# A change to a kernel

A Trainium2 kernel in raw Bass. Each change is traced through the code before it is run; then its result is given, and at the end why.

## The inputs

From the reference program:

~~~python
D_MODEL = 4096
BATCH = 1
SEQ = 256
DEPTH = 1
HEAD_DIM = 128
N_SB_HEADS = 16
N_DIL_HEADS = 16
SB_WIDTH = N_SB_HEADS * HEAD_DIM
DIL_WIDTH = N_DIL_HEADS * HEAD_DIM
MIX_WIDTH = SB_WIDTH + DIL_WIDTH
SPLIT_SIZES = (SB_WIDTH, SB_WIDTH, SB_WIDTH, SB_WIDTH, DIL_WIDTH, DIL_WIDTH, DIL_WIDTH, DIL_WIDTH)
IN_COLS = sum(SPLIT_SIZES)
SPLIT_POINTS = tuple(sum(SPLIT_SIZES[:i + 1]) for i in range(len(SPLIT_SIZES) - 1))
Q_BLOCK = 128
DIL_PAIRS = ((128, 1), (512, 4), (2048, 16))
ALIBI_MAX_BIAS = 8.0
EPS = 1e-6
kernel_name = 'hybrid_stickbreak_dilated_block'
_drawn_inputs = setup_inputs
def setup_inputs(seed: int = 0) -> dict:
    key = jax.random.key(seed)
    ks = jax.random.split(key, 10)
    x = jax.random.normal(ks[0], (BATCH, SEQ, D_MODEL), jnp.float32)
    c = jax.random.normal(ks[1], (BATCH, D_MODEL), jnp.float32)
    w_ada = jax.random.normal(ks[2], (DEPTH, D_MODEL, 3 * D_MODEL), jnp.float32) * D_MODEL ** -0.5
    b_ada = 0.01 * jax.random.normal(ks[3], (DEPTH, 3 * D_MODEL), jnp.float32)
    g_norm = 1.0 + 0.1 * jax.random.normal(ks[4], (DEPTH, D_MODEL), jnp.float32)
    w_in = jax.random.normal(ks[5], (DEPTH, D_MODEL, IN_COLS), jnp.float32) * D_MODEL ** -0.5
    g_sb = 1.0 + 0.1 * jax.random.normal(ks[6], (DEPTH, SB_WIDTH), jnp.float32)
    g_dil = 1.0 + 0.1 * jax.random.normal(ks[7], (DEPTH, DIL_WIDTH), jnp.float32)
    w_out = jax.random.normal(ks[8], (DEPTH, MIX_WIDTH, D_MODEL), jnp.float32) * MIX_WIDTH ** -0.5
    g_final = 1.0 + 0.1 * jax.random.normal(ks[9], (D_MODEL,), jnp.float32)
    return {'x': x, 'c': c, 'w_ada': w_ada, 'b_ada': b_ada, 'g_norm': g_norm,
            'w_in': w_in, 'g_sb': g_sb, 'g_dil': g_dil, 'w_out': w_out, 'g_final': g_final}
def setup_inputs(seed=0):
    import zlib
    import numpy as np
    out = dict(_drawn_inputs(seed))
    spreads = {}
    factors = {'b_ada': 4.867}
    for name, (base, spread) in spreads.items():
        noise = np.random.default_rng([zlib.crc32(name.encode()), seed]).standard_normal(out[name].shape)
        drawn = base * np.exp(spread * noise) if base else spread * noise
        out[name] = jnp.asarray(drawn.astype(out[name].dtype))
    for name, factor in factors.items():
        out[name] = (out[name] * factor).astype(out[name].dtype)
    return out
~~~

## The kernel

This version passes the check below. Parts that the changes do not touch are left out, as marked.

~~~python
from contextlib import ExitStack
import numpy as np
import concourse.bass as bass
from concourse import mybir
F32 = mybir.dt.float32
F32R = mybir.dt.float32r
BF16 = mybir.dt.bfloat16
I32 = mybir.dt.int32
ALU = mybir.AluOpType
ACT = mybir.ActivationFunctionType
AX = mybir.AxisListType
P = 128
S = 256
SB = S // P
D = 4096
KC = D // P
HEADS = 32
SB_HEADS = 16
HG = 4
# ... lines 20 to 49 stand in the diff
VW = P + 1
EPS = 1e-6
INV_SQRT_D = float(P) ** -0.5
# ... lines 53 to 63 stand in the diff
    x_rows = x.rearrange("o (s p) d -> p (o s) d", p=P)
    out_rows = out.rearrange("o (s p) d -> p (o s) d", p=P)
    ada_rows = w_ada.rearrange("l (k p) e -> (l k) p e", p=P)
    ada_tiles = w_ada.rearrange("l (t k p) e -> (l t) p k e", p=P, k=TK)
    in_tiles = w_in.rearrange("l (t k p) e -> (l t) p k e", p=P, k=TK)
    out_tiles = w_out.rearrange("l (t k p) e -> (l t) p k e", p=P, k=TK)
    with ExitStack() as ctx:
        def sb(name, shape, dt=F32):
            return ctx.enter_context(nc.sbuf_tensor(name, shape, dt))
        def sem(name):
            return ctx.enter_context(nc.semaphore(name))
        act_split = sb("act_split", [P, KC, 2 * S], F32R)
        act_t = sb("act_t", [P, KC, S])
        xnew = act_t[:, :, :].rearrange("p k s -> p (k s)").rearrange("p (s d) -> p s d", s=SB)
        ring = sb("ring", [P, RING, TILE])
        w_hi = sb("w_hi", [P, 2, TK, GW], F32R)
        w_lo = sb("w_lo", [P, 2, TK, GW], F32R)
        ada_acc = sb("ada_acc", [P, D])
        mod_acc = ada_acc[:, :].rearrange("p (j kk a e) -> p j kk a e", j=2, kk=2, a=2)
# ... lines 83 to 90 stand in the diff
        v_ones = sb("v_ones", [P, SB, HG, VW])
        attn = sb("attn", [P, 2 * HG * KEYS + 2 * KEYS + 2 * (KEYS + 2)])
        probs = attn[:, 0:HG * KEYS].rearrange("p (j c) -> p j c", j=HG)
        probs_t = attn[:, HG * KEYS:2 * HG * KEYS].rearrange("p (j c) -> p j c", j=HG)
        at = 2 * HG * KEYS
# ... lines 96 to 101 stand in the diff
        pos_n = scratch[:, KEYS:2 * KEYS].bitcast(I32)
        tmp = [scratch[:, (2 + i) * KEYS:(3 + i) * KEYS] for i in range(4)]
# ... lines 104 to 129 left out
        acc = ctx.enter_context(nc.psum_tensor("acc", [P, 4, 512], F32))
        att = ctx.enter_context(nc.psum_tensor("att", [P, 4, 512], F32))
        raw_ready = [sem(f"raw_ready{i}") for i in range(RING)]
        ring_used = sem("ring_used")
        hi_ready = sem("hi_ready")
# ... lines 135 to 143 stand in the diff
        x_ready = sem("x_ready")
        ident_ready = sem("ident_ready")
        zeroed = sem("zeroed")
# ... lines 147 to 157 left out
        mod_summed = sem("mod_summed")
# ... lines 159 to 162 left out
        ones_set = sem("ones_set")
# ... lines 164 to 188 left out
        scaled_v = sem("scaled_v")
        scaled_s = sem("scaled_s")
# ... lines 191 to 211 stand in the diff
            def tile(slot, src):
                sp.dma_start(ring[:, slot, :].rearrange("p (k e) -> p k e", k=TK), src).then_inc(raw_ready[slot], 16)
            def gate(slot, k, half):
# ... lines 215 to 253 stand in the diff
                            ng += 1
                        else:
# ... lines 256 to 262 left out
            def out_piece(v):
                sp.dma_start(g_final_row[:, :], g_final[bass.ds(v * GW, GW)].rearrange("(o e) -> o e", o=1)
                             .to_broadcast([P, GW])).then_inc(xg_ready, 16)
                sp.wait_ge(split_lo, 2 * TPU)
# ... lines 267 to 273 stand in the diff
                        if not isinstance(v, int) or v > 1:
                            sp.wait_ge(gained, v * SB - SB)
# ... lines 276 to 290 left out
        def _(pool):
            pool.memset(ident[:, :], 0.0).then_inc(ident_ready, 1)
            pool.wait_ge(ident_ready, 1)
            pool.affine_select(out=ident[:, :], in_=ident[:, :], compare_op=ALU.not_equal, fill=1.0, base=0,
                               pattern=[[-1, P]], channel_multiplier=1).then_inc(ident_ready, 1)
# ... lines 296 to 302 stand in the diff
            pool.memset(minus_half[:, :, :], -0.5).then_inc(ident_ready, 1)
            pool.wait_ge(ident_ready, 3)
            for s in range(SB):
# ... lines 306 to 312 left out
                pool.tensor_scalar(diag[:, :], ident[:, :], x_sum[:, s:s + 1], None, ALU.mult).then_inc(x_stat, 1)
            def act_lo(i, n):
                pool.wait_ge(split_hi, n + 1)
                pool.tensor_tensor(act_split[:, bass.ds(i * TK, TK), S:2 * S], act_t[:, bass.ds(i * TK, TK), :],
# ... lines 317 to 328 stand in the diff
            with pool.Fori(0, GROUPS - 1) as g:
# ... lines 330 to 337 left out
        def _(act):
# ... lines 339 to 359 left out
            def hi(slot, m, m1):
                act.activation(w_hi[:, m1, :, :].rearrange("p k e -> p (k e)"), ring[:, slot, :], ACT.Copy).then_inc(hi_ready, 1)
# ... lines 362 to 381 left out
            def take(g, t):
                if t < 2:
                    dst = (q_t, k_t)[t]
                    for j in range(HG):
# ... lines 386 to 395 stand in the diff
            def y_hi(i):
                if i == 0:
                    act.wait_ge(acc_done, OUT_ACC)
# ... lines 399 to 417 left out
            def y_job(G, j):
                act.wait_ge(y_turned, G * HG + j // 2 * 2 + 2)
                act.activation(act_t[:, bass.ds(G * HG + j, 1), :].rearrange("p o s -> p (o s)"),
                               att[:, j // 2, (j % 2) * S:(j % 2 + 1) * S], ACT.Copy,
                               scale=vec_t[:, bass.ds(G * HG + j + 2 * KC, 1)]).then_inc(y_taken, 1)
            def job(G, stick, t, n):
                if t == 0 and n < HG:
                    probs_job(G, stick, n)
# ... lines 426 to 472 stand in the diff
                    for i in range(TPU):
                        if t or i:
                            split(g, wide, t, i)
                        if t and i == 0:
                            take(g, t - 1)
# ... lines 478 to 484 stand in the diff
                group(g, False, False)
            G = GROUPS - 1
# ... lines 487 to 500 left out
            def gate_copy(v, par):
                act.wait_ge(gate_ready, v + 1)
                act.wait_ge(acc_taken, v * SB + OUT_ACC - SB)
                act.activation(gate_row[:, par, :], att[:, 2 + par, :], ACT.Copy).then_inc(gate_copied, 1)
# ... lines 505 to 511 stand in the diff
                    out_split(v, i)
# ... lines 513 to 527 left out
        def _(dve):
# ... lines 529 to 573 left out
            def lo(slot, par):
                dve.tensor_tensor(w_lo[:, par, :, :].rearrange("p k e -> p (k e)"), ring[:, slot, :],
                                  w_hi[:, par, :, :].rearrange("p k e -> p (k e)").bitcast(F32), ALU.subtract).then_inc(ring_used, 1)
            def modulate(j):
                dve.wait_ge(mod_summed, j + 1)
                dve.tensor_tensor(mod_t[:, :, :], att[:, 3, 0:2 * TK].rearrange("p (a k) -> p a k", a=2),
                                  bias_t[:, bass.ds(j, 1), :, :].rearrange("p o a k -> p (o a) k"), ALU.add).then_inc(mod_ready, 1)
                dve.wait_ge(mod_ready, j * 2 + 1)
                dve.scalar_tensor_tensor(mul_t[:, :], mod_t[:, 1, :], 1.0, vec_t[:, bass.ds(j * TK + KC, TK)],
                                         ALU.add, ALU.mult).then_inc(mod_ready, 1)
                dve.wait_ge(mod_ready, j * 2 + 2)
                for k in range(TK):
                    chunk = act_t[:, bass.ds(j * TK + k, 1), :].rearrange("p o s -> p (o s)")
                    ins = dve.tensor_scalar(chunk, chunk, mul_t[:, k:k + 1], mod_t[:, 0, k:k + 1], ALU.mult, ALU.add)
# ... lines 588 to 623 stand in the diff
            phase(PHASES - 1, 1)
            modulate(PHASES - 1)
            def gate_tile(slot, k, half):
                cols = ada_acc[:, half * (D // 2):(half + 1) * (D // 2)]
                dve.scalar_tensor_tensor(cols, ring[:, slot, :], c_t[:, bass.ds(k, 1)], cols, ALU.mult, ALU.add).then_inc(ring_used, 1)
# ... lines 629 to 647 stand in the diff
                                  ALU.mult).then_inc(acc_taken, 1)
# ... lines 649 to 670 stand in the diff
                gate_tile(n % RING, g * first[0] + first[1] + i // 2, i % 2)
            def take(g, t):
                if t < 2:
                    dst = (q_t, k_t)[t]
                    for j in range(HG):
                        dve.wait_ge(cross_ready, g * (2 * HG) + t * HG + j + 1 - 2 * HG)
                        if t == 0:
                            dve.scalar_tensor_tensor(dst[:, j, :], acc[:, j, 0:S], INV_SQRT_D, dst[:, j, :],
# ... lines 679 to 692 stand in the diff
                    dve.tensor_tensor_scan(left[:, j % 2, 0:P][:, ::-1], keep[:, j % 2, 0:P][:, ::-1],
                                           stop_mask[:, 0:P][:, ::-1], 1.0, ALU.mult, ALU.max)
                    dve.tensor_tensor_scan(left[:, j % 2, P + 1:KEYS + 1][:, ::-1], keep[:, j % 2, P:KEYS][:, ::-1],
                                           stop_mask[:, P:KEYS][:, ::-1], 1.0, ALU.mult, ALU.max).then_inc(left_ready, 1)
# ... lines 697 to 712 left out
            def variance_job(G, stick):
# ... lines 714 to 722 left out
                dve.scalar_tensor_tensor(den_sq[:, :, :], dens[:, :, :], EPS, dens[:, :, :], ALU.mult, ALU.mult).then_inc(den_step, 1)
                dve.wait_ge(den_step, n + 2)
                dve.scalar_tensor_tensor(sums[:, :, :], sums[:, :, :], 1.0 / P, den_sq[:, :, :], ALU.mult, ALU.add).then_inc(var_ready, 1)
            def norm_job(G, j):
# ... lines 727 to 734 stand in the diff
                    probs_job(G, stick, n)
# ... lines 736 to 742 left out
            def group(g, wide, stick):
                G = g - 1
                for t in range(UNITS):
                    m = 0
                    for i in range(TPU):
                        if t or i:
                            split(g, wide, t, i)
                        if t and i == 0:
# ... lines 751 to 761 stand in the diff
                group(g, False, False)
            G = GROUPS - 1
# ... lines 764 to 818 left out
        def _(pe):
# ... lines 820 to 846 left out
            def rows_tile(i, w, last, bank):
                for kk in range(TK):
                    k = i * TK + kk
                    for s in range(SB):
                        a_hi = act_split[:, k, s * P:(s + 1) * P]
                        a_lo = act_split[:, k, S + s * P:S + (s + 1) * P]
                        pe.matmul(acc[:, bank + s, :], a_hi, w_hi[:, w, kk, :], start=(k == 0), stop=False)
                        pe.matmul(acc[:, bank + s, :], a_hi, w_lo[:, w, kk, :], start=False, stop=False)
                        mm = pe.matmul(acc[:, bank + s, :], a_lo, w_hi[:, w, kk, :], start=False, stop=(k == KC - 1))
                        if last and kk == TK - 1:
                            mm.then_inc(acc_done, 1)
                if not last:
                    mm.then_inc(tile_done, 1)
            def packed_tile(i, w, first_bank, last):
                for kk in range(TK):
                    k = i * TK + kk
                    for e in range(HG):
                        dst = acc[:, first_bank + e // 2, (e % 2) * S:(e % 2 + 1) * S]
                        w_h, w_l = (a[:, w, kk, e * P:(e + 1) * P] for a in (w_hi, w_lo))
                        pe.matmul(dst, w_h, act_split[:, k, 0:S], start=(k == 0 and e % 2 == 0), stop=False, skip_group_check=True)
                        pe.matmul(dst, w_h, act_split[:, k, S:2 * S], start=False, stop=False, skip_group_check=True)
                        mm = pe.matmul(dst, w_l, act_split[:, k, 0:S], start=False, stop=(k == KC - 1), skip_group_check=True)
                        if last and kk == TK - 1 and e % 2 == 1:
                            mm.then_inc(acc_done, 1)
# ... lines 871 to 908 stand in the diff
                            mm = pe.matmul(att[:, 3, a * TK + k:a * TK + k + 1], mod_acc[:, j % 2, kk, a, k * P:(k + 1) * P],
                                           ones[:, 0:1], start=(kk == 0), stop=(kk == 1))
# ... lines 911 to 941 stand in the diff
                for j in range(HG):
                    pe.matmul(att[:, j, 0:P], q_t[:, j, 0:P], k_t[:, j, 0:P], start=True, stop=True)
                    pe.matmul(att[:, j, P:KEYS], q_t[:, j, P:S], k_t[:, j, :], start=True, stop=True).then_inc(scores_ready, 1)
# ... lines 945 to 959 left out
            def turn_y(G):
                pe.wait_ge(y_normed, G * HG + HG)
                for j in range(HG):
                    for s in range(SB):
                        mm = pe.transpose(att[:, j // 2, (j % 2) * S + s * P:(j % 2) * S + (s + 1) * P], y_nat[:, j, s, :], ident[:, :])
                    mm.then_inc(y_turned, 1)
            def group(g, wide, stick):
                unit(g, wide, 0)
                turn_probs(g - 1, stick)
# ... lines 969 to 976 stand in the diff
            with pe.Fori(1, WIDE_GROUPS) as g:
                group(g, True, True)
            with pe.Fori(WIDE_GROUPS, GROUPS) as g:
# ... lines 980 to 986 stand in the diff
                    if first and i == 5:
                        values(G)
                    if i == TPU - 1:
                        if first:
                            turn_y(G)
# ... lines 992 to 998 stand in the diff
            out_unit(0, 0, first=True)
# ... lines 1000 to 1018 left out
~~~

## The check

Each version is built for the chip and then run in the instruction-level simulator with its race detector on. The run must end, and the outputs must be finite and agree with the reference within bounds. A version can fail by a data race, a semaphore race, a deadlock, NaN or inf, wrong values, a read of memory that it has not written, or a refusal by the build. The simulator fills memory that was never written with NaN and refuses most reads of bytes that still belong to an earlier tile.

## Change 1, to the kernel above

~~~diff
--- before.py
+++ after.py
@@ -20,30 +20,40 @@
 GW = HG * P
 GROUPS = HEADS // HG
 SB_GROUPS = SB_HEADS // HG
-UNITS = 4
+PARTS = 4
+UNITS = 3
 TK = 4
 TPU = KC // TK
 TILE = TK * GW
 RING = 4
 PHASES = D // GW
 ADA_TILES = 2 * TPU
+ORDER = [("z", G) for G in range(GROUPS)] + [("q", 0), ("k", 0), ("v", 0)]
+NZ = GROUPS
+PHASE = "a" * (ADA_TILES - len(ORDER) + 1) + "w" + "aw" * (len(ORDER) - 1)
+LAST = "wwwwgwwgwwgwwgw"
+assert PHASE.count("a") == ADA_TILES and PHASE.count("w") == LAST.count("w") == len(ORDER)
+assert len(PHASE) % RING == len(LAST) % RING == RING - 1
 FIRST_ENTRIES = ADA_TILES
-PHASE_ENTRIES = ADA_TILES + UNITS
-LAST_BASE = FIRST_ENTRIES + (PHASES - 1) * PHASE_ENTRIES
-ORDER = [0, 3, 1, 2]
-LAST = ["w", "w", "g", "w", "g", "w", "g", "g"]
-WIDE, NARROW = [3, 7, 10], [4]
+PHASE_USES = len(PHASE)
+LAST_BASE = FIRST_ENTRIES + (PHASES - 1) * (PHASE_USES + 1)
+LAST_USES = FIRST_ENTRIES + (PHASES - 1) * PHASE_USES
+SKIPPED = PHASES
+WIDE = [[2, 5, 8, 11], [2, 5, 8, 11], [2, 5, 8, 11]]
+NARROW = [[3, 8], [4], [4]]
 WIDE_GROUPS = SB_GROUPS + 1
 OUT_UNITS = D // GW
-WIDE_ENTRIES = UNITS * (TPU + len(WIDE))
-NARROW_ENTRIES = UNITS * (TPU + len(NARROW))
-PROJ_BASE = LAST_BASE + len(LAST)
+WIDE_GATES = sum(len(u) for u in WIDE)
+NARROW_GATES = sum(len(u) for u in NARROW)
+WIDE_ENTRIES = UNITS * TPU + WIDE_GATES
+NARROW_ENTRIES = UNITS * TPU + NARROW_GATES
+PROJ_BASE = LAST_BASE + len(LAST) + 1
 NARROW_BASE = PROJ_BASE + (WIDE_GROUPS - 1) * WIDE_ENTRIES
 OUT_BASE = NARROW_BASE + (GROUPS - WIDE_GROUPS) * NARROW_ENTRIES
-assert all(n % RING == 0 for n in (FIRST_ENTRIES, PHASE_ENTRIES, WIDE_ENTRIES, NARROW_ENTRIES, PROJ_BASE))
+assert all(n % RING == 0 for n in (FIRST_ENTRIES, LAST_BASE, WIDE_ENTRIES, NARROW_ENTRIES, PROJ_BASE))
 GATE_LAST = LAST.count("g") // 2
-GATE_WIDE = UNITS * len(WIDE) // 2
-GATE_NARROW = UNITS * len(NARROW) // 2
+GATE_WIDE = WIDE_GATES // 2
+GATE_NARROW = NARROW_GATES // 2
 GATE_BASE_NARROW = GATE_LAST + (WIDE_GROUPS - 1) * GATE_WIDE
 assert GATE_BASE_NARROW + (GROUPS - WIDE_GROUPS) * GATE_NARROW == KC
 KEYS = 3 * P
@@ -53,11 +63,12 @@
 SLOPES = [2.0 ** (-8.0 * (h + 1) / (HEADS - SB_HEADS)) for h in range(HEADS - SB_HEADS)]
 MASKED = -1.0e30
 WINDOW = 128
-ACC_PER_GROUP = 2 * HG + 2 * SB
-ACC_AT = [0, HG, 2 * HG, 2 * HG + SB]
+ACC_PER_GROUP = 2 * HG + SB
+ACC_AT = [0, HG, 2 * HG]
 ACC_FIRST = 2 * 3
 OUT_ACC = ACC_FIRST + (GROUPS - 1) * ACC_PER_GROUP
 TILES_FIRST = 3 * (TPU - 1)
+W_FIRST = TPU * len(ORDER)
 OUT_TILES = TILES_FIRST + (GROUPS - 1) * UNITS * (TPU - 1)
 MASK_STEPS = 14
 def build(nc, x, c, w_ada, b_ada, g_norm, w_in, g_sb, g_dil, w_out, g_final, out):
@@ -83,8 +94,7 @@
         heads_in = sb("heads_in", [P, 4, HG * S])
         q_t = heads_in[:, 0, :].rearrange("p (j s) -> p j s", j=HG)
         k_t = heads_in[:, 1, :].rearrange("p (j s) -> p j s", j=HG)
-        z_gate = heads_in[:, 2, :].rearrange("p (s e) -> p s e", s=SB)
-        z_sigma = heads_in[:, 3, :].rearrange("p (s e) -> p s e", s=SB)
+        squares = heads_in[:, 2, :].rearrange("p (s e) -> p s e", s=SB)
         y_nat = heads_in[:, 3, :].rearrange("p (j s d) -> p j s d", j=HG, s=SB)
         gate_row = heads_in[:, 0, :].rearrange("p (a e) -> p a e", a=2)
         res = heads_in[:, 1, :].rearrange("p (s e) -> p s e", s=SB)
@@ -96,6 +106,9 @@
         keep = attn[:, at:at + 2 * KEYS].rearrange("p (a c) -> p a c", a=2)
         at += 2 * KEYS
         left = attn[:, at:at + 2 * (KEYS + 2)].rearrange("p (a c) -> p a c", a=2)
+        z_sums = [heads_in[:, n, :] for n in (0, 1, 3)] + [
+            attn[:, n * HG * S:(n + 1) * HG * S] for n in range(4)] + [heads_in[:, 2, :]]
+        z_part = v_ones
         x_half = attn[:, 0:D]
         scratch = act_t[:, :, :].rearrange("p k s -> p (k s)")
         pos_t = scratch[:, 0:KEYS].bitcast(I32)
@@ -135,9 +148,11 @@
         tile_done = sem("tile_done")
         z_part_done = sem("z_part_done")
         z_part_taken = sem("z_part_taken")
+        z_summed = sem("z_summed")
+        sigma_ready = sem("sigma_ready")
+        z_ready = sem("z_ready")
         acc_done = sem("acc_done")
         cross_ready = sem("cross_ready")
-        sigma_ready = sem("sigma_ready")
         acc_taken = sem("acc_taken")
         vec_ready = sem("vec_ready")
         gate_seeded = sem("gate_seeded")
@@ -191,21 +206,35 @@
         out_done = sem("out_done")
         def acc_before(g, t):
             return g * ACC_PER_GROUP + ACC_AT[t] + ACC_FIRST - ACC_PER_GROUP
-        def gates_at(wide):
-            return WIDE if wide else NARROW
+        def gates_at(wide, t):
+            return (WIDE if wide else NARROW)[t]
+        def unit_entry(wide, t):
+            return sum(TPU + len(gates_at(wide, u)) for u in range(t))
         def weight_entry(wide, t, i):
-            per = TPU + len(gates_at(wide))
-            return t * per + [e for e in range(per) if e not in gates_at(wide)][i]
-        def group_base(g, wide):
+            return unit_entry(wide, t) + [e for e in range(2 * TPU) if e not in gates_at(wide, t)][i]
+        def group_uses(g, wide):
             if wide:
-                return g * WIDE_ENTRIES + PROJ_BASE - WIDE_ENTRIES
-            return g * NARROW_ENTRIES + NARROW_BASE - WIDE_GROUPS * NARROW_ENTRIES
+                return g * WIDE_ENTRIES + PROJ_BASE - SKIPPED - WIDE_ENTRIES
+            return g * NARROW_ENTRIES + NARROW_BASE - SKIPPED - WIDE_GROUPS * NARROW_ENTRIES
+        def freed(e):
+            return e - RING + 1 + (e < RING - 1)
+        def landed(n, skipped=SKIPPED):
+            return 16 * (n // RING + 1 - (skipped if n % RING == RING - 1 else 0))
+        def phase_wait(eng, j, e):
+            per = (PHASE_USES + 1) // RING - (e % RING == RING - 1)
+            eng.wait_ge(raw_ready[e % RING], j * (16 * per) + landed(FIRST_ENTRIES + e, 0) - 16 * per)
+        def last_wait(eng, e):
+            eng.wait_ge(raw_ready[e % RING], landed(LAST_BASE + e, PHASES - 1))
         def entry_wait(eng, g, wide, n):
             per, base = (WIDE_ENTRIES, PROJ_BASE - WIDE_ENTRIES) if wide else (
                 NARROW_ENTRIES, NARROW_BASE - WIDE_GROUPS * NARROW_ENTRIES)
-            eng.wait_ge(raw_ready[n % RING], g * (16 * per // RING) + 16 * (base // RING + n // RING + 1))
+            eng.wait_ge(raw_ready[n % RING], g * (16 * per // RING) + landed(base + n))
         def out_entry_wait(eng, v, e):
-            eng.wait_ge(raw_ready[e % RING], v * (16 * TPU // RING) + 16 * (OUT_BASE // RING + e // RING + 1))
+            eng.wait_ge(raw_ready[e % RING], v * (16 * TPU // RING) + landed(OUT_BASE + e))
+        def positions(kind, entries):
+            return [e for e, k in enumerate(entries) if k == kind]
+        def z_set(u):
+            return act_t[:, u * TK:(u + 1) * TK, :].rearrange("p k s -> p (k s)")
         block = ctx.enter_context(nc.Block())
         @block.sync
         def _(sp):
@@ -215,39 +244,39 @@
                 lo = 2 * D + half * (D // 2)
                 sp.dma_start(ring[:, slot, :], ada_rows[k, :, lo:lo + D // 2]).then_inc(raw_ready[slot], 16)
             def in_col(g_part, g_rest, t):
-                return g_part * (UNITS * SB_HEADS * P) + g_rest * GW + t * SB_HEADS * P
+                return g_part * (PARTS * SB_HEADS * P) + g_rest * GW + t * SB_HEADS * P
             for n in range(ADA_TILES):
                 if n >= RING:
                     sp.wait_ge(ring_used, n - RING + 1)
                 tile(n % RING, ada_tiles[n // 2, :, :, n % 2 * D:n % 2 * D + GW])
+            def order_col(r):
+                name, G = ORDER[r]
+                return in_col(G // SB_GROUPS, G % SB_GROUPS, "qkvz".index(name))
             with sp.Fori(1, PHASES) as j:
-                for r in range(UNITS):
-                    for a in range(TK + 1):
-                        e = r * (TK + 1) + a
-                        sp.wait_ge(ring_used, j * PHASE_ENTRIES + FIRST_ENTRIES - PHASE_ENTRIES + e - RING + 1)
-                        if a < TK:
-                            n = r * TK + a
-                            tile(e % RING, ada_tiles[n // 2, :, :, bass.ds(j * GW + n % 2 * D, GW)])
-                        else:
-                            tile(e % RING, in_tiles[j - 1, :, :, in_col(0, 0, ORDER[r]):in_col(0, 0, ORDER[r]) + GW])
-            nw = ng = 0
+                for e, kind in enumerate(PHASE):
+                    sp.wait_ge(ring_used, j * PHASE_USES + FIRST_ENTRIES - PHASE_USES + freed(e))
+                    if kind == "a":
+                        n = positions("a", PHASE).index(e)
+                        tile(e % RING, ada_tiles[n // 2, :, :, bass.ds(j * GW + n % 2 * D, GW)])
+                    else:
+                        col = order_col(positions("w", PHASE).index(e))
+                        tile(e % RING, in_tiles[j - 1, :, :, col:col + GW])
             for e, kind in enumerate(LAST):
-                sp.wait_ge(ring_used, LAST_BASE + e - RING + 1)
+                sp.wait_ge(ring_used, LAST_USES + freed(e))
                 if kind == "w":
-                    tile(e % RING, in_tiles[TPU - 1, :, :, in_col(0, 0, ORDER[nw]):in_col(0, 0, ORDER[nw]) + GW])
-                    nw += 1
+                    col = order_col(positions("w", LAST).index(e))
+                    tile(e % RING, in_tiles[TPU - 1, :, :, col:col + GW])
                 else:
-                    gate(e % RING, ng // 2, ng % 2)
-                    ng += 1
+                    n = positions("g", LAST).index(e)
+                    gate(e % RING, n // 2, n % 2)
             def group(g, wide, part, rest):
                 ng = 0
                 for t in range(UNITS):
-                    per = TPU + len(gates_at(wide))
                     i = 0
-                    for e in range(per):
-                        n = t * per + e
-                        sp.wait_ge(ring_used, group_base(g, wide) + n - RING + 1)
-                        if e in gates_at(wide):
+                    for e in range(TPU + len(gates_at(wide, t))):
+                        n = unit_entry(wide, t) + e
+                        sp.wait_ge(ring_used, group_uses(g, wide) + freed(n))
+                        if e in gates_at(wide, t):
                             first = (GATE_WIDE, GATE_LAST - GATE_WIDE) if wide else (
                                 GATE_NARROW, GATE_BASE_NARROW - WIDE_GROUPS * GATE_NARROW)
                             gate(n % RING, g * first[0] + first[1] + ng // 2, ng % 2)
@@ -267,7 +296,7 @@
                 sp.dma_start(xnew[:, :, bass.ds(v * GW, GW)], x_rows[:, :, bass.ds(v * GW, GW)]).then_inc(xg_ready, 16)
             def out_unit(v, first=False):
                 for e in range(TPU):
-                    sp.wait_ge(ring_used, v * TPU + OUT_BASE + e - RING + 1)
+                    sp.wait_ge(ring_used, v * TPU + OUT_BASE - SKIPPED + e - RING + 1)
                     sp.dma_start(ring[:, e % RING, :].rearrange("p (k e) -> p k e", k=TK),
                                  out_tiles[e, :, :, bass.ds(v * GW, GW)]).then_inc(raw_ready[e % RING], 16)
                     if e == 0 and not first:
@@ -296,7 +325,6 @@
             for a, dq in ((0, 0), (1, P), (2, 0)):
                 pool.iota(pos_t[:, a * P:(a + 1) * P], pattern=[[1, P]], base=dq, channel_multiplier=-1)
                 pool.iota(pos_n[:, a * P:(a + 1) * P], pattern=[[-1, P]], base=dq, channel_multiplier=1).then_inc(pos_ready, 1)
-            pool.memset(z_gate, 0.0).then_inc(zeroed, 1)
             pool.memset(ones[:, :], 1.0)
             for h, s in enumerate(SLOPES):
                 pool.memset(slope[:, h:h + 1], s)
@@ -317,12 +345,41 @@
                                    act_split[:, bass.ds(i * TK, TK), 0:S].bitcast(F32), ALU.subtract).then_inc(split_lo, 1)
             pool.wait_ge(x_turned, 2 * TPU)
             pool.memset(v_ones[:, :, :, P:VW], 1.0)
+            pool.memset(attn[:, 0:4 * HG * S], 0.0)
+            pool.memset(heads_in[:, :, :], 0.0).then_inc(zeroed, 1)
+            def z_adds(j, u):
+                for s in range(SB):
+                    n = (u - NZ) * SB + s + 1
+                    pool.wait_ge(z_part_taken, j * (NZ * SB) + n)
+                    if isinstance(j, int) and j == 1:
+                        pool.wait_ge(zeroed, 1)
+                    else:
+                        pool.wait_ge(z_summed, (j - 1) * (NZ * SB) + n)
+                    total = z_sums[u][:, s * GW:(s + 1) * GW]
+                    dst = z_set(u)[:, s * GW:(s + 1) * GW] if isinstance(j, int) and j == PHASES else total
+                    pool.tensor_tensor(dst.rearrange("p (j e) -> p j e", j=HG), z_part[:, s, :, 0:P],
+                                       total.rearrange("p (j e) -> p j e", j=HG), ALU.add).then_inc(z_summed, 1)
+            def z_silu(u):
+                pool.wait_ge(sigma_ready, u + 1)
+                pool.tensor_tensor(z_set(u), z_set(u), z_sums[u], ALU.mult).then_inc(z_ready, 1)
+            act_lo(0, 0)
+            for u in range(NZ):
+                z_adds(1, u)
+            with pool.Fori(2, PHASES) as j:
+                act_lo(j - 1, j - 1)
+                for u in range(NZ):
+                    z_adds(j, u)
+            act_lo(PHASES - 1, PHASES - 1)
+            pool.wait_ge(mod_summed, PHASES)
+            pool.memset(ada_acc[:, :], 0.0).then_inc(zeroed, 1)
+            for u in range(NZ):
+                z_adds(PHASES, u)
+                if u:
+                    z_silu(u - 1)
+            z_silu(NZ - 1)
+            pool.wait_ge(z_ready, NZ)
             pool.memset(left[:, :, P:P + 1], 1.0)
             pool.memset(left[:, :, KEYS + 1:KEYS + 2], 1.0).then_inc(ones_set, 1)
-            with pool.Fori(0, PHASES) as j:
-                act_lo(j, j)
-            pool.wait_ge(mod_summed, PHASES)
-            pool.memset(ada_acc[:, :], 0.0).then_inc(zeroed, 1)
             def group_rstd(g):
                 pool.wait_ge(var_ready, g + 1)
                 pool.tensor_tensor(rstd[:, :, :], sums[:, :, :], minus_half[:, :, :], ALU.pow).then_inc(rstd_ready, 1)
@@ -386,10 +443,6 @@
                         act.wait_ge(acc_done, acc_before(g, t) + j + 1)
                         act.activation(dst[:, j, :], acc[:, j, S:2 * S], ACT.Copy,
                                        scale=(INV_SQRT_D, 1.0)[t]).then_inc(cross_ready, 1)
-                elif t == 3:
-                    for s in range(SB):
-                        act.wait_ge(acc_done, acc_before(g, t) + s + 1)
-                        act.activation(z_gate[:, s, :], acc[:, 2 + s, :], ACT.Sigmoid).then_inc(sigma_ready, 1)
             def h_hi(j):
                 act.wait_ge(h_ready, j + 1)
                 act.activation(act_split[:, bass.ds(j * TK, TK), 0:S], act_t[:, bass.ds(j * TK, TK), :], ACT.Copy).then_inc(split_hi, 1)
@@ -426,47 +479,57 @@
                 elif t == 2 and n < 2:
                     square_job(G, 2 * n)
                     square_job(G, 2 * n + 1)
-                elif t == 3 and n < HG:
-                    y_job(G, n)
-            def phase_split(j, r):
-                m = r % 2
-                if r == 0 and (not isinstance(j, int) or j > 1):
-                    act.wait_ge(tile_done, j * 3 - 4)
-                elif r == 1 and (not isinstance(j, int) or j > 1):
-                    act.wait_ge(tile_done, j * 3 - 3)
-                elif r == 2 and not (isinstance(j, int) and j == PHASES):
-                    act.wait_ge(tile_done, j * 3 - 2)
-                elif r == 2:
-                    act.wait_ge(acc_done, 2)
-                elif r == 3:
-                    act.wait_ge(z_part_done, j * SB)
-                if isinstance(j, int) and j == PHASES:
-                    n = [e for e, kind in enumerate(LAST) if kind == "w"][r]
-                    act.wait_ge(raw_ready[n % RING], 16 * ((LAST_BASE + n) // RING + 1))
-                    hi(n % RING, r, m)
+                elif t == 2 and n == TPU - 2:
+                    for h in range(HG):
+                        y_job(G, h)
+            def multiplied(j, r):
+                if r < NZ:
+                    act.wait_ge(z_part_done, j * (NZ * SB) + (r + 1 - NZ) * SB)
+                elif isinstance(j, int) and j == PHASES:
+                    act.wait_ge(acc_done, (r - NZ + 1) * 2)
                 else:
-                    e = r * (TK + 1) + TK
-                    act.wait_ge(raw_ready[e % RING], j * (16 * PHASE_ENTRIES // RING)
-                                + 16 * ((FIRST_ENTRIES - PHASE_ENTRIES + e) // RING + 1))
-                    hi(e % RING, r, m)
-            h_hi(0)
-            for r in range(UNITS):
-                phase_split(1, r)
-            with act.Fori(2, PHASES) as j:
+                    act.wait_ge(tile_done, j * 3 + r - NZ + 1 - 3)
+            def z_take(j, u, s):
+                n = (u - NZ) * SB + s + 1
+                act.wait_ge(z_part_done, j * (NZ * SB) + n)
+                if not isinstance(j, int) or j > 1 or u:
+                    act.wait_ge(z_summed, j * (NZ * SB) + n - SB)
+                act.activation(z_part[:, s, :, 0:P], att[:, 2 + s, :].rearrange("p (j e) -> p j e", j=HG),
+                               ACT.Copy).then_inc(z_part_taken, 1)
+            def phase(j, par):
                 h_hi(j - 1)
-                for r in range(UNITS):
-                    phase_split(j, r)
-            h_hi(PHASES - 1)
+                for r in range(len(ORDER)):
+                    if 0 <= r - 2 < NZ:
+                        z_take(j, r - 2, 0)
+                    if r >= 2:
+                        multiplied(j, r - 2)
+                    elif not isinstance(j, int) or j > 1:
+                        multiplied(j - 1, len(ORDER) + r - 2)
+                    if isinstance(j, int) and j == PHASES:
+                        e = positions("w", LAST)[r]
+                        last_wait(act, e)
+                    else:
+                        e = positions("w", PHASE)[r]
+                        phase_wait(act, j, e)
+                    hi(e % RING, r, (r + 1 + par) % 2)
+                    if 0 <= r - 2 < NZ:
+                        z_take(j, r - 2, 1)
+                    if isinstance(j, int) and j == PHASES and 0 <= r - 3 < NZ:
+                        z_sigma(r - 3)
+            def z_sigma(u):
+                act.wait_ge(z_summed, (NZ * (PHASES - 1) + u + 1) * SB)
+                act.activation(z_sums[u], z_set(u), ACT.Sigmoid).then_inc(sigma_ready, 1)
+            phase(1, 1)
+            with act.Fori(1, PHASES // 2) as i:
+                phase(i * 2, 0)
+                phase(i * 2 + 1, 1)
             act.wait_ge(zeroed, 2)
             act.dma_start(ada_acc[0:1, :], b_ada[:, 2 * D:3 * D]).then_inc(gate_seeded, 16)
-            for r in range(UNITS):
-                phase_split(PHASES, r)
+            phase(PHASES, 0)
             act.wait_ge(acc_done, 4)
-            act.wait_ge(raw_ready[0], 16 * (PROJ_BASE // RING + 1))
+            act.wait_ge(raw_ready[0], landed(PROJ_BASE))
             hi(0, 0, 0)
-            act.wait_ge(z_part_taken, SB * TPU)
-            for s in range(SB):
-                act.activation(z_sigma[:, s, :], z_gate[:, s, :], ACT.Sigmoid).then_inc(sigma_ready, 1)
+            act.wait_ge(ones_set, 1)
             def group(g, wide, stick):
                 G = g - 1
                 for t in range(UNITS):
@@ -478,7 +541,6 @@
                         if i >= 1:
                             job(G, stick, t, i - 1)
                 split(g, wide, 0, 0, ahead=True)
-                take(g, 3)
             with act.Fori(1, WIDE_GROUPS) as g:
                 group(g, True, True)
             with act.Fori(WIDE_GROUPS, GROUPS) as g:
@@ -505,7 +567,7 @@
             def square_res(v):
                 for s in range(SB):
                     act.wait_ge(res_ready, v * SB + s + 1)
-                    act.activation(z_gate[:, s, :], res[:, s, :], ACT.Square,
+                    act.activation(squares[:, s, :], res[:, s, :], ACT.Square,
                                    accum_out=out_sums[:, s, bass.ds(v, 1)]).then_inc(res_squared, 1)
             def out_unit(v, par):
                 for i in range(TPU):
@@ -588,36 +650,30 @@
                 ins.then_inc(h_ready, 1)
             def split(g, wide, t, i, ahead=False):
                 m = UNITS * TPU if ahead else t * TPU + i
-                dve.wait_ge(hi_ready, g * (UNITS * TPU) + m + 1)
+                dve.wait_ge(hi_ready, g * (UNITS * TPU) + W_FIRST - UNITS * TPU + m + 1)
                 n = (WIDE_ENTRIES if wide else NARROW_ENTRIES) if ahead else weight_entry(wide, t, i)
                 lo(n % RING, i % 2)
-            def z_part(j):
-                for s in range(SB):
-                    dve.wait_ge(z_part_done, j * SB + s + 1 - SB)
-                    dve.tensor_tensor(z_gate[:, s, :], att[:, 2 + s, :], z_gate[:, s, :], ALU.add).then_inc(z_part_taken, 1)
             for n in range(ADA_TILES):
                 dve.wait_ge(raw_ready[n % RING], 16 * (n // RING + 1))
                 if n >= 2:
                     dve.wait_ge(ring_used, n - 1)
                 ada(n % RING, 0, 0, n)
             dve.wait_ge(x_copied, 2 * TPU)
-            dve.wait_ge(zeroed, 1)
             def phase(j, par):
-                for r in range(UNITS):
-                    for a in range(TK):
-                        e = r * (TK + 1) + a
-                        n = r * TK + a
-                        dve.wait_ge(raw_ready[e % RING], j * (16 * PHASE_ENTRIES // RING)
-                                    + 16 * ((FIRST_ENTRIES - PHASE_ENTRIES + e) // RING + 1))
+                n = r = 0
+                for e, kind in enumerate(PHASE):
+                    if kind == "a":
+                        phase_wait(dve, j, e)
                         if n >= 2:
-                            dve.wait_ge(ring_used, j * PHASE_ENTRIES + FIRST_ENTRIES - PHASE_ENTRIES + e - 1)
+                            dve.wait_ge(ring_used, j * PHASE_USES + FIRST_ENTRIES - PHASE_USES + e - 1)
                         ada(e % RING, j, par, n)
-                    if r == 0:
-                        modulate(j - 1)
-                    dve.wait_ge(hi_ready, j * UNITS + r + 1 - UNITS)
-                    lo((r * (TK + 1) + TK) % RING, r % 2)
-                    if r == 2:
-                        z_part(j)
+                        n += 1
+                        if n == 4:
+                            modulate(j - 1)
+                    else:
+                        dve.wait_ge(hi_ready, j * len(ORDER) + r + 1 - len(ORDER))
+                        lo(e % RING, (r + 1 + par) % 2)
+                        r += 1
             with dve.Fori(0, (PHASES - 1) // 2) as i:
                 phase(i * 2 + 1, 1)
                 phase(i * 2 + 2, 0)
@@ -629,19 +685,18 @@
             nw = ng = 0
             for e, kind in enumerate(LAST):
                 if kind == "w":
-                    dve.wait_ge(hi_ready, (PHASES - 1) * UNITS + nw + 1)
-                    lo(e % RING, nw % 2)
+                    dve.wait_ge(hi_ready, (PHASES - 1) * len(ORDER) + nw + 1)
+                    lo(e % RING, (nw + 1) % 2)
                     nw += 1
-                    if nw == 3:
-                        z_part(PHASES)
                 else:
                     if ng == 0:
                         dve.wait_ge(gate_seeded, 16)
                     if ng >= 2:
-                        dve.wait_ge(ring_used, LAST_BASE + e - 1)
-                    dve.wait_ge(raw_ready[e % RING], 16 * ((LAST_BASE + e) // RING + 1))
+                        dve.wait_ge(ring_used, LAST_USES + e - 1)
+                    last_wait(dve, e)
                     gate_tile(e % RING, ng // 2, ng % 2)
                     ng += 1
+            dve.wait_ge(z_ready, 2)
             dve.wait_ge(acc_done, 2)
             for b in range(2):
                 dve.tensor_scalar(q_t[:, 2 * b:2 * b + 2, :].rearrange("p j s -> p (j s)"), acc[:, b, :], INV_SQRT_D, None,
@@ -649,22 +704,18 @@
             dve.wait_ge(acc_done, 4)
             for b in range(2):
                 dve.tensor_copy(k_t[:, 2 * b:2 * b + 2, :].rearrange("p j s -> p (j s)"), acc[:, 2 + b, :]).then_inc(acc_taken, 1)
-            dve.wait_ge(hi_ready, UNITS * TPU + 1)
-            lo(0, 0)
             dve.wait_ge(ones_set, 1)
             for s in range(SB):
                 dve.wait_ge(acc_done, 4 + s + 1)
                 dve.tensor_copy(v_ones[:, s, :, 0:P], att[:, s, :].rearrange("p (j e) -> p j e", j=HG)).then_inc(acc_taken, 1)
-            for s in range(SB):
-                dve.wait_ge(sigma_ready, s + 1)
-                dve.tensor_tensor(z_gate[:, s, :], z_gate[:, s, :], z_sigma[:, s, :], ALU.mult)
+            dve.wait_ge(hi_ready, W_FIRST + 1)
+            lo(0, 0)
             def out_split(v, i):
-                dve.wait_ge(hi_ready, v * TPU + GROUPS * UNITS * TPU + i + 1)
+                dve.wait_ge(hi_ready, v * TPU + W_FIRST + (GROUPS - 1) * UNITS * TPU + i + 1)
                 lo(i % RING, i % 2)
             def gate(g, wide, t, m):
-                per = TPU + len(gates_at(wide))
-                n = t * per + gates_at(wide)[m]
-                i = t * len(gates_at(wide)) + m
+                n = unit_entry(wide, t) + gates_at(wide, t)[m]
+                i = sum(len(gates_at(wide, u)) for u in range(t)) + m
                 entry_wait(dve, g, wide, n)
                 first = (GATE_WIDE, GATE_LAST - GATE_WIDE) if wide else (
                     GATE_NARROW, GATE_BASE_NARROW - WIDE_GROUPS * GATE_NARROW)
@@ -679,14 +730,10 @@
                                                      ALU.mult, ALU.add).then_inc(acc_taken, 1)
                         else:
                             dve.tensor_tensor(dst[:, j, :], acc[:, j, 0:S], dst[:, j, :], ALU.add).then_inc(acc_taken, 1)
-                elif t == 2:
+                else:
                     for s in range(SB):
                         dve.wait_ge(acc_done, acc_before(g, t) + s + 1)
                         dve.tensor_copy(v_ones[:, s, :, 0:P], acc[:, s, :].rearrange("p (j e) -> p j e", j=HG)).then_inc(acc_taken, 1)
-                else:
-                    for s in range(SB):
-                        dve.wait_ge(sigma_ready, g * SB + s + 1)
-                        dve.tensor_tensor(z_gate[:, s, :], acc[:, 2 + s, :], z_gate[:, s, :], ALU.mult).then_inc(acc_taken, 1)
             def probs_job(G, stick, j):
                 if stick:
                     dve.wait_ge(keep_ready, G * HG + j + 1)
@@ -727,8 +774,10 @@
                 if j == 0:
                     dve.wait_ge(rstd_ready, G + 1)
                 for s in range(SB):
+                    at = s * GW + j * P
+                    z = act_t[:, bass.ds(G * TK + at // S, 1), at % S:at % S + P].rearrange("p o e -> p (o e)")
                     ins = dve.scalar_tensor_tensor(y_nat[:, j, s, :], att[:, j, s * VW:s * VW + P], rstd[:, j, s:s + 1],
-                                                   z_gate[:, s, j * P:(j + 1) * P], ALU.mult, ALU.mult)
+                                                   z, ALU.mult, ALU.mult)
                 ins.then_inc(y_normed, 1)
             def job(G, stick, t, n):
                 if t == 0 and n < HG:
@@ -751,11 +800,12 @@
                             take(g, t - 1)
                         if i >= 1:
                             job(G, stick, t, i - 1)
-                        while m < len(gates_at(wide)) and (i == TPU - 1 or weight_entry(wide, 0, i + 1) > gates_at(wide)[m]):
+                        while m < len(gates_at(wide, t)) and (
+                                i == TPU - 1 or weight_entry(wide, t, i + 1) > unit_entry(wide, t) + gates_at(wide, t)[m]):
                             gate(g, wide, t, m)
                             m += 1
                 split(g, wide, 0, 0, ahead=True)
-                take(g, 3)
+                take(g, 2)
             with dve.Fori(1, WIDE_GROUPS) as g:
                 group(g, True, True)
             with dve.Fori(WIDE_GROUPS, GROUPS) as g:
@@ -871,38 +921,39 @@
                 if not last:
                     mm.then_inc(tile_done, 1)
             def phase_tile(j, r):
-                i = j - 1
+                i, w = j - 1, (j + r + 1) % 2
                 if j < PHASES:
-                    pe.wait_ge(ring_used, FIRST_ENTRIES + (j - 1) * PHASE_ENTRIES + r * (TK + 1) + TK + 1)
+                    pe.wait_ge(ring_used, FIRST_ENTRIES + (j - 1) * PHASE_USES + positions("w", PHASE)[r] + 1)
                 else:
-                    pe.wait_ge(ring_used, LAST_BASE + [e for e, kind in enumerate(LAST) if kind == "w"][r] + 1)
+                    pe.wait_ge(ring_used, LAST_USES + positions("w", LAST)[r] + 1)
                 if r == 0:
                     pe.wait_ge(split_lo, j)
-                t = ORDER[r]
-                if t < 2:
-                    packed_tile(i, r % 2, 2 * t, i == TPU - 1)
+                t = ORDER[r][0]
+                if t in "qk":
+                    packed_tile(i, w, 2 * "qk".index(t), i == TPU - 1)
                     return
-                for kk in range(TK):
-                    k = i * TK + kk
-                    for s in range(SB):
+                for s in range(SB):
+                    if t == "z" and (j > 1 or r):
+                        pe.wait_ge(z_part_taken, ((j - 1) * NZ + r - 1) * SB + s + 1)
+                    for kk in range(TK):
+                        k = i * TK + kk
                         a_hi = act_split[:, k, s * P:(s + 1) * P]
                         a_lo = act_split[:, k, S + s * P:S + (s + 1) * P]
-                        dst = att[:, 2 * (t - 2) + s, :]
-                        begin, end = (k == 0, k == KC - 1) if t == 2 else (kk == 0, kk == TK - 1)
-                        pe.matmul(dst, a_hi, w_hi[:, r % 2, kk, :], start=begin, stop=False)
-                        pe.matmul(dst, a_hi, w_lo[:, r % 2, kk, :], start=False, stop=False)
-                        mm = pe.matmul(dst, a_lo, w_hi[:, r % 2, kk, :], start=False, stop=end)
-                        if kk == TK - 1 and t == 3:
-                            mm.then_inc(z_part_done, 1)
-                        elif kk == TK - 1 and i == TPU - 1:
-                            mm.then_inc(acc_done, 1)
-                if t == 2 and i < TPU - 1:
+                        dst = att[:, (2 if t == "z" else 0) + s, :]
+                        begin, end = (k == 0, k == KC - 1) if t == "v" else (kk == 0, kk == TK - 1)
+                        pe.matmul(dst, a_hi, w_hi[:, w, kk, :], start=begin, stop=False)
+                        pe.matmul(dst, a_hi, w_lo[:, w, kk, :], start=False, stop=False)
+                        mm = pe.matmul(dst, a_lo, w_hi[:, w, kk, :], start=False, stop=end)
+                    if t == "z":
+                        mm.then_inc(z_part_done, 1)
+                    elif i == TPU - 1:
+                        mm.then_inc(acc_done, 1)
+                if t == "v" and i < TPU - 1:
                     mm.then_inc(tile_done, 1)
             def column_sums(j):
-                end = FIRST_ENTRIES if j == 0 else FIRST_ENTRIES + (j - 1) * PHASE_ENTRIES + PHASE_ENTRIES - 1
-                pe.wait_ge(ring_used, end)
+                pe.wait_ge(ring_used, FIRST_ENTRIES + (j * PHASE_USES - 1 if j else 0))
                 if j:
-                    pe.wait_ge(z_part_taken, j * SB)
+                    pe.wait_ge(z_part_taken, j * NZ * SB)
                 for a in range(2):
                     for k in range(TK):
                         for kk in range(2):
@@ -911,31 +962,31 @@
                 mm.then_inc(mod_summed, 1)
             column_sums(0)
             for j in range(1, PHASES):
-                for r in range(UNITS - 1):
+                for r in range(len(ORDER) - 1):
                     phase_tile(j, r)
                 column_sums(j)
-                phase_tile(j, UNITS - 1)
-            for r in range(UNITS):
+                phase_tile(j, len(ORDER) - 1)
+            for r in range(len(ORDER)):
                 phase_tile(PHASES, r)
             def unit(g, wide, t):
                 if t == 0:
                     pe.wait_ge(acc_taken, acc_before(g, 0))
                 elif t == 1:
                     pe.wait_ge(acc_taken, acc_before(g, 1))
-                elif t == 2:
+                else:
                     pe.wait_ge(acc_taken, acc_before(g, 1) + SB)
-                elif t == 3:
-                    pe.wait_ge(acc_taken, acc_before(g, 2))
                 for i in range(TPU):
-                    pe.wait_ge(ring_used, group_base(g, wide) + weight_entry(wide, t, i) + 1)
+                    if t == 2 and i == TPU - 1:
+                        turn_y(g - 1)
+                    pe.wait_ge(ring_used, group_uses(g, wide) + weight_entry(wide, t, i) + 1)
                     if t < 2:
                         turned_tile(i, i % 2, i == TPU - 1)
                     else:
-                        rows_tile(i, i % 2, i == TPU - 1, 2 * (t - 2))
+                        rows_tile(i, i % 2, i == TPU - 1, 0)
             def scores(g):
                 if isinstance(g, int):
                     pe.wait_ge(acc_taken, ACC_FIRST)
-                    pe.wait_ge(z_part_taken, SB * TPU)
+                    pe.wait_ge(z_part_taken, NZ * SB * PHASES)
                 else:
                     pe.wait_ge(acc_taken, acc_before(g, 2))
                     pe.wait_ge(y_taken, g * HG)
@@ -969,8 +1020,6 @@
                 unit(g, wide, 1)
                 values(g - 1)
                 unit(g, wide, 2)
-                turn_y(g - 1)
-                unit(g, wide, 3)
                 scores(g)
             scores(0)
             pe.wait_ge(ones_set, 1)
@@ -980,7 +1029,7 @@
                 group(g, False, False)
             G = GROUPS - 1
             def out_unit(v, par, first=False):
-                pe.wait_ge(acc_taken, v * SB + OUT_ACC - SB)
+                pe.wait_ge(acc_taken, OUT_ACC if first else v * SB + OUT_ACC - SB)
                 for i in range(TPU):
                     if first and i == 4:
                         turn_probs(G, False)
@@ -992,7 +1041,7 @@
                         else:
                             pe.wait_ge(gate_copied, v - 1) if not isinstance(v, int) or v > 1 else None
                         pe.matmul(att[:, 2 + par, :], ones[:, :], ada_acc[:, bass.ds(v * GW, GW)], start=True, stop=True).then_inc(gate_ready, 1)
-                    pe.wait_ge(ring_used, v * TPU + OUT_BASE + i + 1)
+                    pe.wait_ge(ring_used, v * TPU + OUT_BASE - SKIPPED + i + 1)
                     if first:
                         pe.wait_ge(split_lo, TPU + i + 1)
                     rows_tile(i, i % 2, i == TPU - 1, 2 * par)
~~~

### Trace

1. Hunks in order.
- Constants: `UNITS` 4 to 3, `ORDER` of 11 entries, strings `PHASE` and `LAST`, `SKIPPED`, new gate lists, `ACC_PER_GROUP`, `W_FIRST`.
- Buffers: `z_gate` and `z_sigma` go. `z_sums` (in `heads_in` and `attn`), `z_part` (an alias of `v_ones`) and `z_set` (in `act_t`) come.
- Semaphores: `z_summed`, `z_ready`; `sigma_ready` moved.
- Helpers: `freed`, `landed`, `phase_wait`, `last_wait`, `group_uses`, `unit_entry`.
- SP: load loops follow the strings.
- Pool: the `z_gate` memset goes; memsets of `attn` and `heads_in`, `z_adds` and `z_silu` come; `act_lo` is reordered around the `ada_acc` memset.
- ACT: `take` t=3 goes; `phase`, `z_take`, `z_sigma` come; `h_hi` moves into `phase`.
- DVE: `z_part` work goes, and the norm reads z from `act_t`.
- PE: z tiles on att banks 2 and 3, v on banks 0 and 1; unit 3 goes and `turn_y` moves into unit 2.

2. Constants. `PHASE` has 6+1+20 = 27 entries with 16 a and 11 w; `LAST` has 15 with 11 w and 4 g. `LAST_BASE` = 16+7*28 = 212, `LAST_USES` = 16+7*27 = 205, `PROJ_BASE` = 228. The wide groups have 24+12 = 36 entries, the narrow ones 24+4 = 28, so `NARROW_BASE` = 372 and `OUT_BASE` = 456. Gates: 2+4*6+3*2 = 32 = KC. All the asserts hold.

3. Does a ring reload overtake a reader? For phase e=0, the slot 0 predecessor is e=24 of a 27-use phase, so the count must be base-2; `freed(0)` = -2. For e=3, the predecessor is e=23 and needs -3; `freed(3)` = 0 is stricter. For e=4, `freed` = 1, which is entry 0 used. Wide n=0 needs -3 and waits for -2, also stricter; the entry awaited is already loaded, so no cycle results. `phase_wait` for e=3, j=1: per = 7-1 = 6, landed(19,0) = 80, so the wait is for 80, the fifth load of slot 3. Closed.

4. Does the weight-buffer parity agree? ACT and DVE use `(r + 1 + par) % 2`, PE uses `(j + r + 1) % 2`, and par is j%2 in phases 1 to 8. Phase 1 ends on r=10 at index 0, and phase 2 starts at index 1. In phase 8 r=9 is index 0, and `act.wait_ge(acc_done, 4)` covers it before `hi(0, 0, 0)`. Closed.

5. Are the z semaphores consistent? For phase 1, u=0, s=0: n = -15, and `z_take` waits `z_part_done` >= 1. For j=2, u=0, s=0 it waits `z_summed` >= 32-15-2 = 15, which is the previous reader of z_part[0] (u=7, s=0 is number 15). `z_adds` for j=2 waits `z_summed` >= 16-15 = 1, the former total's write. PE's z tile at j=2, r=0, s=0 waits `z_part_taken` >= (8-1)*2+1 = 15. Closed.

6. Is PSUM bank 3 shared safely between column sums and z? `column_sums(j)` waits `z_part_taken` >= 16j, after all z copies of that phase. The next z tile at r=0 waits `split_lo` >= j, which follows `modulate(j-1)` through `h_ready` and `split_hi`. Closed.

7. Are `z_sums` written before their first read? Pool memsets `attn[:, 0:4096]` and then `heads_in` with `zeroed` +1; `z_adds` of phase 1 waits `zeroed` >= 1. `attn` is 3072+768+772 = 4612 wide, so the slice fits. Both memsets cover the same partitions, so each Pool core finishes the first before the second, as the Trainium skill's GPSIMD reference describes a core starting its next share when the former is finished. Closed.

8. Does the z in `act_t` get overwritten by y too soon? `norm_job` reads chunks G*4 to G*4+3, and `y_job(G, j)` overwrites them. PE's `turn_y` waits `y_normed` >= G*4+4, and `y_job` waits `y_turned`. Closed.

9. The order around phase 8 on Pool and ACT. Pool runs:
`act_lo(PHASES - 1, PHASES - 1)`
`pool.wait_ge(mod_summed, PHASES)`
`pool.memset(ada_acc[:, :], 0.0).then_inc(zeroed, 1)`.
Inside, `act_lo` begins with `pool.wait_ge(split_hi, n + 1)`, n=7, so Pool needs `split_hi` >= 8 before the memset.
ACT runs `phase(1, 1)`, then `act.Fori(1, PHASES // 2)`, i = 1, 2, 3, which is phases 2 to 7, then
`act.wait_ge(zeroed, 2)`, the b_ada DMA, and `phase(PHASES, 0)`.
Who gives the eighth `split_hi`? `phase(j, par)` begins with `h_hi(j - 1)`, one increment each. Phases 1 to 7 give `h_hi(0)` to `h_hi(6)`, so 7. `h_hi(7)` is the first thing in `phase(8, 0)`, after the wait. The separate `h_hi(PHASES - 1)` that stood before the wait is deleted.

10. Can `zeroed` reach 2 otherwise? Its printed increments are the `heads_in` memset (1) and the `ada_acc` memset (2). The old code also had just two, the `z_gate` memset and the `ada_acc` memset, against the same wait of 2. Can `split_hi` reach 8 otherwise? The old numbering gave `act_lo(j, j)` the value j+1 from one `h_hi` per chunk; an extra early increment would have released it before its data existed. Parts of Pool and ACT are left out, but the printed numbering leaves no room for a further increment at this point. So ACT stands at `zeroed` >= 2 with the value 1, and Pool at `split_hi` >= 8 with the value 7. Each waits on an instruction behind the other's wait. The engines' streams are in order, so neither is skipped.

11. Is that point reached? Phase 7: ACT needs `z_summed` from Pool's `z_adds(7, u)`, which stands inside Pool's `Fori(2, PHASES)`, j = 2 to 7, after `act_lo(6, 6)`; `split_hi` is 7 by then. ACT's r=10 of phase 7 needs `tile_done` >= 19, q of that phase, which PE gives. Pool finishes j=7 and arrives at `act_lo(7, 7)`. PE completes phase 7 only with the last weights, which ACT has already split, and then waits `split_lo` >= 8 in `phase_tile(8, 0)`, which Pool never gives. DVE can run `modulate(7)`, so `h_ready` is not the missing piece. SP stalls on `ring_used` in `LAST`.

12. Remaining places. `z_sigma(u)` waits `z_summed` >= (56+u+1)*2, and `z_silu(u)` waits `sigma_ready` >= u+1; these would pair without a cycle. Wide gates at spacing 3 put the same `ada_acc` half 6 entries apart, while a load implies uses up to n-4. In narrow groups the gates stand at 3, 8, 14 and 23. New Pool operands all lie in SBUF, and no tensor grows.

13. Weighing. Ring counts, parity, z handshakes and aliases close. The cycle between ACT's `act.wait_ge(zeroed, 2)` and Pool's `act_lo(PHASES - 1, PHASES - 1)` is met on every schedule before phase 8. No earlier race was found in printed lines. The forecast is a deadlock.

Verdict before the run: it deadlocks (chance of passing: 3 in 100).

### Result

The version deadlocked.

~~~text
DeadlockException: Deadlock detected!
simulate(): machine quiescent with 11 timeline(s) still parked — deadlock:
  Core 0: ACT waits for PL, PL waits for ACT.
  The program has branches, so an instruction said to be still to come may never run.
  Core 0: ACT is stuck at I-1976 (DMACopy, kernel.py:527): zeroed (Sem119) is 1 and must be >= 2. PL I-1431 (Memset, kernel.py:374) would add 1, but comes 1 instruction after I-1429, where PL is stuck.
  Core 0: PL is stuck at I-1429 (TensorTensor, kernel.py:344): split_hi (Sem134) is 7 and must be >= 8. ACT I-1978 (Activation, kernel.py:448) would add 1, but comes 1 instruction after I-1976, where ACT is stuck; 8 more instructions would add to it.
  Core 0: PE is stuck at I-7560 (EventSemaphore, just before kernel.py:944): ring_used (Sem104) is 205 and must be >= 206. DVE I-3978 (TensorTensor, kernel.py:637) would add 1, but DVE is stuck at it; 110 more instructions would add to it.
  Core 0: DVE is stuck at I-3978 (TensorTensor, kernel.py:637): hi_ready (Sem105) is 77 and must be >= 78. ACT I
~~~

## Trying a fix

Step 9 found it: ACT waits at `act.wait_ge(zeroed, 2)` with `zeroed` 1, Pool in `act_lo(PHASES - 1, PHASES - 1)` with `split_hi` 7 of 8. The memset must precede that `act_lo`. The message's ACT entry after DVE is cut off.

~~~diff
--- before.py
+++ after.py
@@ -370,7 +370,7 @@
                 for u in range(NZ):
                     z_adds(j, u)
-            act_lo(PHASES - 1, PHASES - 1)
             pool.wait_ge(mod_summed, PHASES)
             pool.memset(ada_acc[:, :], 0.0).then_inc(zeroed, 1)
+            act_lo(PHASES - 1, PHASES - 1)
             for u in range(NZ):
                 z_adds(PHASES, u)
~~~

The eighth `mod_summed` comes from `column_sums(7)`, which needs only phase 7 work, so Pool can raise `zeroed` to 2. ACT then reaches `h_hi(7)` and Pool's `act_lo` gets `split_hi` 8 before `z_adds(8, 0)` overwrites `act_t`. No count or size changes. The risk is code that never ran: the last phase's sigmoid handshake, the wide and narrow groups, and left-out jobs. Its printed counts close, so a pass is more likely than not. Chance of passing: 80 in 100.

The patched version passed the check.

The pass confirms that setting the `ada_acc` memset before the last `act_lo` cures the deadlock; the patched version was not run on a chip. All of change 1 stays. Unlike in the first kernel, `h_hi(7)` waits for the memset, which is the order that change 1 gave it; the patch puts the last `act_lo` behind the memset too. The try's "The memset must precede that `act_lo`" is too strong, because ACT is another place to mend: its wait and `b_ada` DMA could follow `h_hi(7)` inside the last phase.

## Why change 1 failed

An engine's instructions are taken in order, so one behind a blocked wait cannot supply the increment that the wait needs. The code and the message give this rule. Before the change, `h_hi(PHASES - 1)` stood ahead of `act.wait_ge(zeroed, 2)` and protected these lines.

A chip would hang too, since the cycle needs no timing: the Trainium skill's page "Debugging Trainium Hangs" lists unsatisfiable semaphore waits as a cause (not run).

The trace in hindsight. Step 9 decided it, and step 10 counted it.

Step 1 is false in "`act_lo` is reordered around the `ada_acc` memset": before and after change 1, all eight `act_lo` calls of the phases stand ahead of that memset.

Step 11 is false in "then waits `split_lo` >= 8": `phase_tile(8, 0)` first waits `ring_used` >= 205 + 0 + 1 = 206, and PE is parked there at 205.

Step 3 is false in "Wide n=0 needs -3 and waits for -2, also stricter" for the first wide group. `LAST` has 15 entries, the slot 0 predecessor is e=12, so the need is 13 - 15 = -2, exactly the wait. The -3 holds for later wide groups (33 - 36). Step 3's phase counts for e=0 and e=3 likewise hold only from phase 2 on: in phase 1 the predecessors are entries 12 and 15 of the first 16, counted from 0, so e=0 needs 13 - 16 = -3, and e=3 needs 16 - 16 = 0, exactly the wait and not less. The conclusion stands, and the patched version passed with these waits unchanged.

Step 10 rested partly on left-out Pool and ACT lines; the message settles both counts.

To carry over. When a producing call is moved later in an engine's stream, into a helper or not, check every wait that now stands ahead of it: if the increment that such a wait needs stands behind a wait for the moved call, directly or through further engines, the engines stop each other.
